# Two transformer layers with linear attention, softmax attention, MLPs and gated embeddings

A Trainium2 kernel in Tile, and a series of changes to it. Each change is traced through the code, then its result is given.

`Net` describes two layers (`mixer1`, `out1b`, `mlp`, `ple`, `mixer2`, a second `mlp`, `final`) over 1024 tokens in eight tiles of 128, and records every instruction with `op`. Most matmul operands are split into an F32R high part and low part, and `p3` lists three of the four products, which `mm` sums in PSUM; ACT, DVE and POOL do the elementwise work, and SP issues the DMAs. `op` derives dependencies in call order from overlapping boxes in `t.acc`, and the scheduler then picks ready operations by priority from one heap per engine. SBUF tiles are placed in 35 blocks of 1024 words and one of 512, PSUM tiles in eight banks, while `XH` and `XL` are permanent. Operations of a later phase that open SBUF tiles start early only while a reserve of free words remains, and `mlp` issues the up projection of group `gi + 1` before the down projection of group `gi`.

## The inputs

The reference program's inputs, by name, type and shape:

~~~text
x: float32 [1, 1024, 1024]
p: float32 [1, 1, 1024, 256]
positions: int32 [1, 1024]
attn_norm: float32 [1, 1024]
w_in: float32 [1, 1024, 1968]
gla_gate_w2: float32 [1, 16, 256]
gla_gate_b: float32 [1, 256]
gla_out_norm: float32 [1, 128]
mla_q_norm: float32 [1, 256]
mla_w_uq: float32 [1, 256, 768]
mla_kv_norm: float32 [1, 128]
mla_w_ukv: float32 [1, 128, 1024]
qk_norm_q: float32 [1, 96]
qk_norm_k: float32 [1, 96]
w_out: float32 [1, 1024, 1024]
mlp_norm: float32 [1, 1024]
w_mlp_up: float32 [1, 1024, 4096]
w_mlp_down: float32 [1, 4096, 1024]
ple_norm: float32 [1, 1024]
w_ple_gate: float32 [1, 1024, 1024]
b_ple_gate: float32 [1, 1024]
w_ple_proj: float32 [1, 256, 1024]
g_mix_pre_2: float32 [1, 1024]
w_in_2: float32 [1, 1024, 3328]
b_in_2: float32 [1, 3328]
w_pool_2: float32 [1, 4, 128, 128]
pool_scale_2: float32 [1, 512]
attn_sinks_2: float32 [1, 8]
w_branch_pool_2: float32 [1, 512, 1024]
w_branch_attn_2: float32 [1, 512, 1024]
w_out_2: float32 [1, 1024, 1024]
g_mix_post_2: float32 [1, 1024]
g_mlp_pre_2: float32 [1, 1024]
w_up_2: float32 [1, 1024, 4096]
w_down_2: float32 [1, 4096, 1024]
g_mlp_post_2: float32 [1, 1024]
~~~

## The kernel

This version passes the check below. Parts that the changes do not touch are left out, as marked.

~~~python
import heapq
from contextlib import ExitStack
import numpy as np
import concourse.bass as bass
import concourse.tile as tile
from concourse import mybir
F32 = mybir.dt.float32
F32R = mybir.dt.float32r
BF16 = mybir.dt.bfloat16
I32 = mybir.dt.int32
U8 = mybir.dt.uint8
AF = mybir.ActivationFunctionType
ALU = mybir.AluOpType
AX = mybir.AxisListType
BLOCK = 1024
NBLOCK = 35
EXTRA = 512
KEEP = 256
BANKS = 8
BYTES = {F32: 4, F32R: 4, BF16: 2, I32: 4, U8: 1}
TABLE = {
    AF.Exp: "natural_log_exp_and_others",
# ... lines 23 to 26 left out
class View:
    __slots__ = ("t", "steps", "box", "_ap")
    def __init__(self, t, steps=(), box=None):
        self.t = t
        self.steps = steps
        self.box = box if box is not None else tuple((0, n) for n in t.shape)
        self._ap = None
# ... lines 34 to 49 left out
    def re(self, pat, **kw):
        return View(self.t, self.steps + (("re", pat, kw),), self.box)
    def cast(self, dt):
        return View(self.t, self.steps + (("cast", dt),), self.box)
    def bc(self, shape):
        return View(self.t, self.steps + (("bc", shape),), self.box)
    def pb(self, shape):
        return View(self.t, self.steps + (("pb", shape),), self.box)
    def un(self, axis):
        return View(self.t, self.steps + (("un", axis),), self.box)
    def ap(self, base):
# ... lines 61 to 76 left out
    def shape(self):
        if self._ap is None:
            self._ap = self.ap(self.t.base(None))
        return self._ap.shape
    @property
    def n(self):
        r = 1
        for x in self.shape[1:]:
            r *= x
        return r
    @property
    def psum(self):
        return self.t.kind == "ps"
    def real(self):
        return self.ap(self.t.base(self.t.addr))
class Ten(View):
    __slots__ = ("sch", "kind", "shp", "dt", "name", "stream", "addr", "size", "acc",
                 "left", "first", "keep", "fixed", "end")
    def __init__(self, sch, kind, shape, dt, name, stream, keep=False, fixed=None):
        self.sch = sch
        self.kind = kind
# ... lines 98 to 124 left out
    def shape(self):
        return self.shp
    def base(self, addr):
# ... lines 128 to 133 left out
        if self.kind == "sb":
# ... lines 135 to 138 left out
            else:
                hold, off, _ = addr
                a = hold.tile()[0:self.shp[0], off:off + words]
# ... lines 142 to 153 left out
def overlap(a, b):
    return all(x[0] < y[1] and y[0] < x[1] for x, y in zip(a, b))
def covers(a, b):
    return all(x[0] <= y[0] and y[1] <= x[1] for x, y in zip(a, b))
# ... lines 158 to 161 left out
    def __init__(self, n):
        self.free = [(0, n)]
# ... lines 164 to 198 left out
class Hold:
    def __init__(self, pool, words, dt):
        self.pool = pool
        self.words = words
        self.dt = dt
        self.ap = None
    def tile(self):
        if self.ap is None:
            self.ap = self.pool.tile([128, self.words], self.dt, tag="b", name="b")
        return self.ap
class Blocks:
# ... lines 210 to 248 left out
    def give(self, addr, n):
        _, a, i = addr
        self.space[i].give(a, n)
        self.used[i] -= n
        if self.used[i] == 0:
            self.clock += 1
            self.when[i] = self.clock
    def room(self, t):
        cls = (t.dt == F32R, t.size <= 64)
        return sum(w - u for (_, w), u, c in zip(self.pools, self.used, self.cls) if u == 0 or c[0] == cls[0])
class Stream:
    def __init__(self, s, name):
        self.s = s
        self.name = name
    def __enter__(self):
        self.old = self.s.stream
        self.s.stream = self.name
    def __exit__(self, *a):
        self.s.stream = self.old
class Clock:
    TICK = 10240 / 3
    NEED = 3120.0
    SPAN = 1700.0
    MARGIN = 500.0
    COLD = 3400.0
    DENSE = (2.2, 1.5)
    HOW = 1
    WANT = 1.0
    def __init__(self):
        self.k = 0
        self.count = 0.0
        self.fast = False
        self.seg = []
    def roll(self, t):
        k = int(t / self.TICK)
        if k > self.k:
            self.fast = k == self.k + 1 and self.count >= self.NEED
            self.k = k
            self.count = 0.0
    def run(self, t, cost, cols):
        e = self.step(t, cost, cols)
        self.seg.append((t, e, cols))
        return e
# ... lines 292 to 318 left out
class Sched:
    XLAT = 150.0
    SLAT = 127.0
    PATIENCE = 12000.0
    RESERVE = 9000
    WINDOW = 24
# ... lines 325 to 339 left out
    def perm(self, ap, name):
        t = Ten(self, "fix", tuple(ap.shape), ap.dtype, name, self.stream, True, ap)
        return t
    def sb(self, shape, dt=F32, name="t", keep=False):
        t = Ten(self, "sb", shape, dt, name, self.stream, keep)
        self.tens.append(t)
        return t
    def ps(self, shape, name="ps"):
        t = Ten(self, "ps", shape, F32, name, self.stream)
        self.tens.append(t)
        return t
    def fix(self, ap, name):
        t = Ten(self, "dram", tuple(ap.shape), ap.dtype, name, self.stream, True, ap)
        return t
    def on(self, stream):
        return Stream(self, stream)
    def limit(self, **kw):
        q = dict(self._q)
        for k, v in kw.items():
            q[tuple(k.split("_")) if "_" in k else k] = v
        self._q = q
    def op(self, eng, cost, emit, reads, writes, nbytes=0, table=None, cols=0.0):
        reads = list(reads) + self.after
        o = Op()
        o.i = len(self.ops)
        o.eng = eng
        o.cost = cost
        o.emit = emit
        o.bytes = nbytes
        o.stream = self.stream
        o.prio = o.i + self.bias
        o.quota = self._q
        o.table = table
        o.cols = cols
        o.phase = self.phase
        o.outs = []
        o.news = []
        o.label = self.label
        deps = {}
        tens = {}
        for v in reads:
            t = v.t
            tens[id(t)] = t
            if t.kind in ("sb", "ps") and t.first is None:
                raise RuntimeError(f"read of unwritten {t.name}")
            for (p, box, w) in t.acc:
                if w and overlap(box, v.box):
                    deps[p.i] = True
        for v in writes:
            t = v.t
            tens[id(t)] = t
            if t.first is None:
                t.first = o
                if t.kind in ("sb", "ps"):
                    o.news.append(t)
            keepacc = []
            for e in t.acc:
                (p, box, w) = e
                if overlap(box, v.box):
                    deps.setdefault(p.i, w)
                    if covers(v.box, box):
                        continue
                keepacc.append(e)
            t.acc = keepacc
        for v in reads:
            v.t.acc.append((o, v.box, False))
        for v in writes:
            v.t.acc.append((o, v.box, True))
        for t in tens.values():
            if t.first is not None and t.first is not o:
                deps.setdefault(t.first.i, None)
        deps.pop(o.i, None)
        o.deps = deps
        o.tens = list(tens.values())
        for t in o.tens:
            t.left += 1
        self.ops.append(o)
        return o
    def run(self, verbose=False):
# ... lines 419 to 446 left out
        def avail(o):
            if o.ready <= t:
                heapq.heappush(heaps[o.eng], (o.prio, o.i))
            else:
                heapq.heappush(future[o.eng], (o.ready, o.prio, o.i))
        for o in ops:
            if o.nleft == 0:
                avail(o)
        def can(o):
            if o.phase > minp[0]:
                if o.phase > minp[0] + 1:
                    return False
                for x in o.news:
                    if x.kind == "sb" and sp["sb"].room(x) < o.quota.get(("reserve", o.stream), o.quota.get("reserve", self.RESERVE)) + x.size:
                        return False
                    if x.kind == "ps":
                        f = o.quota.get("floor", 0)
                        if sum(max(0, a + m - max(a, f)) for a, m in sp["ps"].free) < 2 + x.size:
                            return False
            taken = []
            ok = True
            for x in o.news:
                k = (x.stream, x.kind)
                q = o.quota.get(k)
                lst = order[k]
                p = ptr[k]
                pend = 0
                n = 0
                while lst[p] is not x:
                    if lst[p].addr is None and all(lst[p] is not y for y, _ in taken):
                        pend += lst[p].size
                        n += 1
                        if n > self.WINDOW:
# ... lines 480 to 661 left out
class Ops:
    def __init__(self, s):
        self.s = s
        self.nc = s.nc
    @staticmethod
    def _v(*xs):
        return [x for x in xs if isinstance(x, View)]
    @staticmethod
    def _r(x):
        return x.real() if isinstance(x, View) else x
    def mm(self, out, pairs, first=True, last=True, chunk=8):
        r = self._r
        nc = self.nc
        n = len(pairs)
        for c0 in range(0, n, chunk):
            part = pairs[c0:c0 + chunk]
            cost = 0.0
            cols = 0.0
            for l, m, *_ in part:
                w, c = m.n, l.n
                cols += w * l.shape[0] / 128.0 * (4 if m.real_dt() == F32 else 0.35 if c <= 64 and w <= 128 else 1)
                if m.real_dt() == F32R:
                    cost += max(w / 2.4, c / 1.2) + 2
                elif m.real_dt() == F32:
                    cost += 2 * max(w / 1.2, c / 1.2) + 5
                else:
                    cost += max(w, 60) / 2.4 + 3
            def emit(part=part, c0=c0):
                for j, (l, m, *d) in enumerate(part):
                    i = c0 + j
                    got = nc.tensor.matmul(r(d[0] if d else out), r(l), r(m), start=(first and i == 0), stop=(last and i == n - 1))
                return got
            reads = []
            for l, m, *_ in part:
                reads += [l, m]
            if not (first and c0 == 0):
                reads.append(out)
            self.s.op("PE", cost, emit, reads, [out], cols=cols)
    def tr(self, out, in_, ident):
        r = self._r
        self.s.op("PE", max(in_.shape[0], in_.n) / 1.2 + 2, lambda: self.nc.tensor.transpose(r(out), r(in_), r(ident)), [in_, ident], [out],
                  cols=2 * in_.shape[0] * in_.shape[0] / 128.0)
    def act(self, out, in_, func, bias=None, scale=None, accum=None):
        r = self._r
        cost = (55 if in_.psum else 95) + in_.n * 0.832 + (93 if accum is not None else 0) + 90 * bool(self._v(bias, scale))
        def emit():
            kw = {}
            if bias is not None:
                kw["bias"] = r(bias)
            if scale is not None:
                kw["scale"] = r(scale)
            if accum is not None:
                kw["accum_out"] = r(accum)
            return self.nc.scalar.activation(out=r(out), in_=r(in_), func=func, **kw)
        self.s.op("ACT", cost, emit, self._v(in_, bias, scale), self._v(out, accum), table=TABLE.get(func))
    def _dve(self, n, fast):
        return 69 + n * (0.52 if fast else 1.042)
    def tt(self, out, a, b, op, eng="DVE"):
        r = self._r
        if eng == "DVE":
            self.s.op("DVE", self._dve(out.n, False),
                      lambda: self.nc.vector.tensor_tensor(out=r(out), in0=r(a), in1=r(b), op=op), [a, b], [out])
        else:
            self.s.op("POOL", (460 if op == ALU.pow else 147 + 1.67 * out.n if any(st[0] == "bc" for st in b.steps) else 124 + 2.15 * out.n),
                      lambda: self.nc.gpsimd.tensor_tensor(out=r(out), in0=r(a), in1=r(b), op=op), [a, b], [out])
    def ts(self, out, a, s1, op0, s2=None, op1=None, eng="DVE"):
        r = self._r
        e = self.nc.vector if eng == "DVE" else self.nc.gpsimd
        def emit():
            kw = {}
            if op1 is not None:
                kw = dict(scalar2=r(s2), op1=op1)
            else:
                kw = dict(scalar2=None)
            return e.tensor_scalar(out=r(out), in0=r(a), scalar1=r(s1), op0=op0, **kw)
        cost = self._dve(out.n, not a.psum) if eng == "DVE" else 100 + 1.0 * out.n
        if self._v(s1, s2):
            cost = cost + 60 * len(self._v(s1, s2)) if eng == "DVE" else 260 + 3.33 * out.n
        self.s.op(eng, cost, emit, self._v(a, s1, s2), [out])
    def stt(self, out, a, s, b, op0, op1):
        r = self._r
        self.s.op("DVE", self._dve(out.n, False) + 60 * isinstance(s, View),
                  lambda: self.nc.vector.scalar_tensor_tensor(out=r(out), in0=r(a), scalar=r(s), in1=r(b), op0=op0, op1=op1),
                  self._v(a, s, b), [out])
    def cp(self, out, a):
        r = self._r
        self.s.op("DVE", self._dve(out.n, not a.psum),
                  lambda: self.nc.vector.tensor_copy(out=r(out), in_=r(a)), [a], [out])
    def red(self, out, a, op):
        r = self._r
        self.s.op("DVE", self._dve(a.n, False),
                  lambda: self.nc.vector.tensor_reduce(out=r(out), in_=r(a), op=op, axis=AX.X), [a], [out])
    def cpred(self, out, mask, data):
        r = self._r
        self.s.op("DVE", self._dve(out.n, False),
                  lambda: self.nc.vector.copy_predicated(out=r(out), mask=r(mask), data=r(data)), [mask, data, out], [out])
    def recip(self, out, a):
        r = self._r
        self.s.op("DVE", 69 + 6.3 * out.n, lambda: self.nc.vector.reciprocal(out=r(out), in_=r(a)), [a], [out])
    def scan(self, out, a, b, init, op0, op1):
        r = self._r
        self.s.op("DVE", self._dve(out.n, False),
                  lambda: self.nc.vector.tensor_tensor_scan(out=r(out), data0=r(a), data1=r(b), initial=init, op0=op0, op1=op1),
                  [a, b], [out])
    def memset(self, out, val, eng="DVE"):
        r = self._r
        e = self.nc.vector if eng == "DVE" else self.nc.gpsimd
        self.s.op(eng, (69 if out.psum else 8) + 0.52 * out.n, lambda: e.memset(r(out), val), [], [out])
    def dma(self, out, in_):
        r = self._r
        n = 1
        for x in out.shape:
            n *= x
        self.s.op("SP", 60.0, lambda: self.nc.sync.dma_start(out=r(out), in_=r(in_)), [in_], [out], nbytes=n * 4)
def _real_dt(v):
    dt = v.t.dt
    for s in v.steps:
        if s[0] == "cast":
            dt = s[1]
    return dt
View.real_dt = _real_dt
S = 1024
D = 1024
NT = 8
EPS = 1e-6
SPAN = 256
INV2PI = 0.15915494309189535
MAGIC = 12582912.0
PI2_A = 6.28125
PI2_B = 0.00193500518798828125
PI2_C = 3.0199159819564e-07
LEVELS = (64, 32, 16, 8, 4, 2, 1)
def cut(v, j, w=512):
    return v[:, j * w:(j + 1) * w]
RN = 2048
PAIRS = [(2 * i, 2 * i + 1) for i in range(16)]
MLPG = (PAIRS[:14] + [(28, 29, 30, 31)], PAIRS)
RSV = 9000
OUTP = 1
OUTB = 2500
APS = dict(l_sb=3072, w_sb=13312, m_ps=1, f_ps=2, g_ps=3, a_ps=7, raw_sb=3072, kv_sb=9216, reserve=9000)
class Net(Ops):
    def __init__(self, s, ins, cst, out, scratch, perm):
# ... lines 805 to 809 left out
        self.ident = perm("ident", [128, 128], F32)
        self.dma(self.ident, cst["ident"])
        self.mhalf = perm("mhalf", [128, 1], F32)
        self.memset(self.mhalf, -0.5)
        self.one = perm("one", [128, 1], F32)
        self.memset(self.one, 1.0)
        self.XH = perm("XH", [128, NT, 8, 128], F32R)
        self.XL = perm("XL", [128, NT, 8, 128], F32R)
        self.x = lambda tt, k: (self.XH[:, tt, k, :], self.XL[:, tt, k, :])
    def load(self, name, src, shape, dt=F32, keep=False):
        t = self.s.sb(shape, dt, name, keep)
        self.dma(t, src)
        return t
    def fetch(self, name, src, shape):
        keep = self.s.stream
        self.s.stream = "l"
        t = self.load(name, src, shape)
        self.s.stream = keep
        return t
    def gain(self, name, lo=0, hi=None, keep=False):
        src = self.i[name]
        hi = src.shp[-1] if hi is None else hi
        t = self.s.sb([128, hi - lo], F32, name, keep)
        self.dma(t, src[0:1, lo:hi].pb([128, hi - lo]))
        return t
    def split(self, raw, H, L):
        self.act(H, raw, AF.Copy)
        self.tt(L, raw, H.cast(F32), ALU.subtract)
    def wsplit(self, src, a, b, name="w"):
        keep = self.s.stream
        self.s.stream = "w"
        if not isinstance(src, (list, tuple)):
            src = [(None, src)]
        with self.s.on("raw"):
            raw = self.s.sb([128, a, b], F32, "raw")
        for dst, v in src:
            self.dma(raw if dst is None else raw[dst], v)
        H = self.s.sb([128, a, b], F32R, "wH")
        L = self.s.sb([128, a, b], F32R, "wL")
        self.split(raw, H, L)
        self.s.stream = keep
        return H, L
    @staticmethod
    def p3(lh, ll, mh, ml):
        return [(lh, mh), (lh, ml), (ll, mh)]
    def wcols(self, name, c0, c1, kn=8, k0=0):
        w = self.i[name]
        n = c1 - c0
        return [self.wsplit(w[0, k * 256:(k + 1) * 256, c0:c1].re("(k p) c -> p k c", p=128), 2, n)
                for k in range(k0 // 2, (k0 + kn) // 2)]
    def wstat(self, name, c0, rows=8):
        w = self.i[name]
        return self.wsplit(w[0, :, c0:c0 + 128].re("(k p) c -> p k c", p=128), rows, 128)
    def tmajor(self, ps, tt, W, x):
# ... lines 864 to 867 left out
        self.mm(ps, pr)
    def fmajor(self, ps, hf, H, L, XH, XL, nk=8):
        pr = []
        for k in range(nk):
            pr += self.p3(H[:, k, :], L[:, k, :], XH[:, hf * 4:hf * 4 + 4, k, :], XL[:, hf * 4:hf * 4 + 4, k, :])
        self.mm(ps, pr)
    def newton(self, r, v, n):
        t = self.s.sb([128, n], F32, "nt")
        if n == 1:
            self.ts(t, r, r, ALU.mult, v, ALU.mult)
        else:
            self.tt(t, r, r, ALU.mult)
            self.tt(t, t, v, ALU.mult)
        self.ts(t, t, -0.5, ALU.mult, 1.5, ALU.add)
        r1 = self.s.sb([128, n], F32, "nr")
        self.tt(r1, r, t, ALU.mult)
        return r1
    def rsq(self, v, n, how):
        r = self.s.sb([128, n], F32, "r")
        if how == "pow":
            self.tt(r, v, self.mhalf if n == 1 else self.mhalf.bc([128, n]), ALU.pow, eng="POOL")
        else:
            l = self.s.sb([128, n], F32, "lnv")
            self.act(l, v, AF.Ln)
            self.act(r, l, AF.Exp, scale=-0.5)
        return self.newton(r, v, n)
    def rms(self, x, n, how="pow", halves=1, junk=None):
        w = n // halves
        ss = self.s.sb([128, halves], F32, "ss")
        for i in range(halves):
            sq = self.s.sb([128, w], F32, "sq") if junk is None else junk
            self.act(sq, x[:, i * w:(i + 1) * w], AF.Square, scale=n ** -0.5, accum=ss[:, i:i + 1])
        v = self.s.sb([128, 1], F32, "v")
        if halves == 1:
            self.ts(v, ss, EPS, ALU.add)
        else:
            self.ts(v, ss[:, 0:1], ss[:, 1:2], ALU.add, EPS, ALU.add)
        return self.rsq(v, 1, how)
    def to_x(self, src, tt, k0, n, XH, XL):
        for q in range(0, n, 4):
            m = min(4, n - q)
            ps = self.s.ps([128, m, 128], "trp")
            for j in range(m):
                self.tr(ps[:, j, :], src[:, (q + j) * 128:(q + j + 1) * 128], self.ident)
            H = XH[:, tt, k0 + q:k0 + q + m, :]
            self.act(H, ps, AF.Copy)
            self.tt(XL[:, tt, k0 + q:k0 + q + m, :], ps, H.cast(F32), ALU.subtract)
    def norm_x(self, ht, tt, g, how="pow"):
        with self.s.on("n"):
            xn = self.s.sb([128, D], F32, "xn")
            r = self.rms(ht, D, how, junk=xn)
            self.stt(xn, ht, r, g, ALU.mult, ALU.mult)
            self.to_x(xn, tt, 0, 8, self.XH, self.XL)
    def tables1(self):
        s = self.s
        pos = s.sb([128, NT], I32, "pos")
        self.dma(pos, self.i["positions"][0, :].re("(t p) -> p t", p=128))
        pf = s.sb([128, NT], F32, "posf")
        self.cp(pf, pos)
        inv = self.load("invf", self.cst["invf"][0:1, :].pb([128, 16]), [128, 16])
        sh = [128, NT, 16]
        ang = s.sb(sh, F32, "ang")
        self.tt(ang, pf.un(2).bc(sh), inv.un(1).bc(sh), ALU.mult)
        n = s.sb(sh, F32, "rn")
        self.ts(n, ang, INV2PI, ALU.mult, MAGIC, ALU.add)
        self.ts(n, n, MAGIC, ALU.subtract)
        fl = lambda v: v.re("p a b -> p (a b)")
        for c in (PI2_A, PI2_B, PI2_C):
            self.stt(fl(ang), fl(n), -c, fl(ang), ALU.mult, ALU.add)
        self.ts(ang, ang, 3.1415925, ALU.min, -3.1415925, ALU.max)
        sn = s.sb(sh, F32, "sin")
        cs = s.sb(sh, F32, "cos")
        self.act(sn, ang, AF.Sin)
        self.act(cs, ang, AF.Abs)
        self.ts(cs, cs, -1.0, ALU.mult, 1.5707963267948966, ALU.add)
        self.act(cs, cs, AF.Sin)
        self.T = {}
        for nm in ("qk_norm_q", "qk_norm_k"):
            g = self.gain(nm, 64, 96)
            a = s.sb([128, NT, 32], F32, "T1")
            b = s.sb([128, NT, 32], F32, "T2")
            for h in range(2):
                gb = g[:, h * 16:(h + 1) * 16].un(1).bc(sh)
                self.tt(a[:, :, h * 16:(h + 1) * 16], cs, gb, ALU.mult)
                self.tt(b[:, :, (1 - h) * 16:(2 - h) * 16], sn, gb, ALU.mult)
            self.ts(b[:, :, 0:16], b[:, :, 0:16], -1.0, ALU.mult)
            gc = s.sb([96, 1], F32, "gc")
            self.memset(gc[64:96], 1.0)
            self.dma(gc[0:64], self.i[nm][0:1, 0:64].re("o d -> d o"))
            self.T[nm] = (a, b, gc)
    def rope(self, x, H, half, T1, T2, lo, tmp):
        w = 2 * half
        a = self.s.sb([128, H, w], F32, tmp + "a")
        b = self.s.sb([128, H, w], F32, tmp + "b")
        xr = x[:, :, lo:lo + w]
        self.tt(a, xr, T1.un(1).bc([128, H, w]), ALU.mult)
        self.tt(b[:, :, 0:half], x[:, :, lo + half:lo + w], T2[:, 0:half].un(1).bc([128, H, half]), ALU.mult)
        self.tt(b[:, :, half:w], x[:, :, lo:lo + half], T2[:, half:w].un(1).bc([128, H, half]), ALU.mult)
        return a, b
    def qkv1(self, tt, pc):
# ... lines 968 to 972 left out
        v = s.sb([128, 2], F32, "v2")
        for j, (lo, hi) in enumerate(((0, 256), (256, 384))):
            sq = s.sb([128, hi - lo], F32, "sq")
            ss = s.sb([128, 1], F32, "ss")
            self.act(sq, c[:, lo:hi], AF.Square, accum=ss)
            self.ts(v[:, j:j + 1], ss, 1.0 / (hi - lo), ALU.mult, EPS, ALU.add)
        skr = s.sb([128, 1], F32, "skr")
        sqr = s.sb([128, 32], F32, "sqr")
# ... lines 981 to 1001 left out
        for j in range(2):
            pr = []
            for k in range(2):
                H, L = uq[k]
# ... lines 1006 to 1012 left out
        for j in range(2):
            H, L = ukv
# ... lines 1015 to 1027 left out
        self.tt(qn, qn, r16[:, 0:8].un(2).bc([128, 8, 96]), ALU.mult)
        self.dma(self.d_v[:, tt], vn)
        T1, T2, gcq = self.T["qk_norm_q"]
        a, b = self.rope(qn, 8, 16, T1[:, tt, :], T2[:, tt, :], 64, "rq")
        self.tt(qn[:, :, 64:96], a, b, ALU.add)
# ... lines 1033 to 1036 left out
        self.tt(kn[:, :, 64:96], a.bc([128, 8, 32]), r16[:, 8:16].un(2).bc([128, 8, 32]), ALU.mult)
        for src, gc, dst in ((qn, gcq, self.d_q), (kn, gck, self.d_k)):
            o = s.sb([96, 8, 128], F32, "qkT")
            for j in range(2):
                ps = s.ps([96, 4, 128], "trq")
                for h in range(4):
                    self.tr(ps[:, h, :], src[:, j * 4 + h, :], self.ident)
                self.act(o[:, j * 4:j * 4 + 4, :], ps, AF.Copy, scale=gc)
            self.dma(dst[:, :, tt * 128:(tt + 1) * 128], o)
        s.stream = "m"
    def attn1(self, pr):
        s = self.s
        s.label = f"attn{pr}"
        scale = 96.0 ** -0.5
        def part(src, shape, st="kv"):
            with s.on("raw"):
                raw = s.sb(shape, F32, "raw")
            self.dma(raw, src)
            with s.on(st):
                H = s.sb(shape, F32R, "kvH")
                L = s.sb(shape, F32R, "kvL")
            self.split(raw, H, L)
            return H, L
        K = [part(self.d_k[:, 2 * pr + j, :], [96, S]) for j in range(2)]
        vH, vL = part(self.d_v[:, :, 2 * pr:2 * pr + 2, :].re("p t h d -> p t (h d)"), [128, NT, 128])
        s.stream = "a"
        for qp in range(NT // 2):
            QH, QL = part(self.d_q[:, 2 * pr:2 * pr + 2, qp * 256:(qp + 1) * 256], [96, 2, 256], "a")
            units = []
            for j in range(2):
                for u in range(2):
                    units.append((j, u) + self.scores(K[j], QH[:, j, u * 128:(u + 1) * 128], QL[:, j, u * 128:(u + 1) * 128],
                                                      2 * qp + u + 1, scale))
            po = s.ps([64, 2, 256], "po")
            n0, n1 = 2 * qp + 1, 2 * qp + 2
            for j in range(2):
                PH, PL = [], []
                P0, P1 = units[2 * j][2], units[2 * j + 1][2]
                for b0 in range(0, n1, 2):
                    pT = s.ps([128, 2, 2, 128], "pT")
                    PH.append(s.sb([128, 2, 2, 128], F32R, "PH"))
                    PL.append(s.sb([128, 2, 2, 128], F32R, "PL"))
                    for b in (b0, b0 + 1):
                        for u, P in ((0, P0), (1, P1)):
                            if b < 2 * qp + u + 1:
                                self.tr(pT[:, b - b0, u, :], P[:, b, :], self.ident)
                    for lo, hi, u in ((b0, b0 + 2, 0),) if b0 + 1 < n0 else ((b0, b0 + 1, 0), (b0 + 1, b0 + 2, 1)):
                        H = PH[-1][:, lo - b0:hi - b0, u:2, :]
                        src = pT[:, lo - b0:hi - b0, u:2, :]
                        self.act(H, src, AF.Copy)
                        self.tt(PL[-1][:, lo - b0:hi - b0, u:2, :], src, H.cast(F32), ALU.subtract)
                d = slice(j * 64, j * 64 + 64)
                fl = lambda v: v.re("p u t -> p (u t)")
                pv = []
                for b in range(n0):
                    pv += self.p3(vH[:, b, d], vL[:, b, d], fl(PH[b // 2][:, b % 2]), fl(PL[b // 2][:, b % 2]))
                last = self.p3(vH[:, n0, d], vL[:, n0, d], PH[-1][:, 1, 1, :], PL[-1][:, 1, 1, :])
                pv[1:1] = [(l, m, po[:, j, 128:256]) for l, m in last]
                self.mm(po[:, j, :], pv, chunk=len(pv))
            for j in range(2):
                d = slice(j * 64, j * 64 + 64)
                H = self.XH[d, 2 * qp:2 * qp + 2, 4 + pr, :]
                pv = po[:, j, :].re("p (u t) -> p u t", u=2)
                self.act(H, pv, AF.Copy)
                self.tt(self.XL[d, 2 * qp:2 * qp + 2, 4 + pr, :], pv, H.cast(F32), ALU.subtract)
        s.stream = "m"
    def scores(self, K, qH, qL, nk, scale):
        s = self.s
        kH, kL = K
        cuts = [(0, nk)] if nk <= 4 else [(0, (nk + 1) // 2), ((nk + 1) // 2, nk)]
        ng = len(cuts)
        mg = s.sb([128, ng], F32, "mg")
        nm = s.sb([128, ng], F32, "nm")
        sm = s.sb([128, ng], F32, "sums")
        P = s.sb([128, nk, 128], F32, "P")
        for g, (b0, b1) in enumerate(cuts):
            n = b1 - b0
            pS = s.ps([128, n, 128], "pS")
            w = slice(b0 * 128, b1 * 128)
            self.mm(pS.re("p a b -> p (a b)"), self.p3(qH, qL, kH[:, w], kL[:, w]))
            if b1 == nk:
                self.memset(pS[0:64, n - 1, 64:128], -1e30)
            self.red(mg[:, g:g + 1], pS.re("p a b -> p (a b)"), ALU.max)
            self.ts(nm[:, g:g + 1], mg[:, g:g + 1], -scale, ALU.mult)
            self.act(P[:, b0:b1, :], pS, AF.Exp, bias=nm[:, g:g + 1], scale=scale, accum=sm[:, g:g + 1])
        f = s.sb([128, ng], F32, "fac")
        if ng == 1:
            self.recip(f, sm)
        else:
            e = s.sb([128, 2], F32, "e")
            M = s.sb([128, 1], F32, "M")
            self.red(M, nm, ALU.min)
            self.act(e, nm, AF.Exp, bias=M, scale=-1.0)
            self.tt(sm, sm, e, ALU.mult)
            R = s.sb([128, 1], F32, "R")
            self.red(R, sm, ALU.add)
            self.recip(R, R)
            self.ts(f, e, R, ALU.mult)
        for g, (b0, b1) in enumerate(cuts):
            Pg = P[:, b0:b1, :]
            self.tt(Pg, Pg, f[:, g:g + 1].un(2).bc([128, b1 - b0, 128]), ALU.mult, eng="POOL")
        return (P,)
    def gla_prep(self, hf, qk, bT):
        s = self.s
        s.stream = "g"
        s.label = f"glap{hf}"
        res = []
        for p in range(2):
# ... lines 1145 to 1163 left out
            AT = s.sb([128, 8, 128], F32, "AT")
            self.tt(AT, self.ident.un(1).bc([128, 8, 128]), pd.re("p w j -> p (w j)").un(2).bc([128, 8, 128]), ALU.mult)
            for li, B in enumerate(LEVELS):
# ... lines 1167 to 1177 left out
                Z = self.RZ[p][li % 2]
# ... lines 1179 to 1190 left out
            E = s.sb([128, 4, 128], F32, "E")
# ... lines 1192 to 1249 left out
    def gla_gate(self, pg):
        G = self.s.sb([128, 4, 128], F32, "G")
# ... lines 1252 to 1265 left out
    def mixer1(self):
        s = self.s
        XH, XL = self.XH, self.XL
# ... lines 1269 to 1279 left out
        def wc(k):
            rows = w[0, k * 256:(k + 1) * 256]
            return self.wsplit([((slice(None), slice(None), slice(0, 416)), rows[:, 1552:1968].re("(k p) c -> p k c", p=128)),
                                ((slice(None), slice(None), slice(416, 432)), rows[:, 1024:1040].re("(k p) c -> p k c", p=128))],
                               2, 432)
        xt[1] = self.fetch("x", x[0, 128:256, :], [128, D])
        WC = [wc(k) for k in range(4)]
# ... lines 1287 to 1295 left out
        for tt in range(NT):
# ... lines 1297 to 1302 left out
            if tt == 0:
                W = self.wcols("w_in", 512, 768)
# ... lines 1305 to 1327 left out
        W = [self.wstat("w_in", m * 128) for m in range(4)]
# ... lines 1329 to 1341 left out
        W = self.wcols("w_in", 768, 1024)
# ... lines 1343 to 1347 left out
        W = self.wcols("w_in", 1040, 1552)
        G = []
# ... lines 1350 to 1370 left out
    def out1a(self):
# ... lines 1372 to 1378 left out
        for c in range(2):
            s.label = f"wouta{c}"
            W = self.wcols("w_out", c * 512, c * 512 + 512, kn=4)
            for tt in range(NT):
# ... lines 1383 to 1385 left out
                self.tmajor(ps, tt, W, self.x)
                self.tt(cut(self.h[tt], c), ps, xr, ALU.add)
    def out1b(self):
        s = self.s
        s.phase += 1
        s.limit(l_sb=3072, w_sb=18432, m_ps=4, floor=0, reserve=9000)
        for c in range(2):
            s.label = f"wout{c}"
            W = self.wcols("w_out", c * 512, c * 512 + 512, kn=4, k0=4)
            if c == 1:
                g = self.gain("mlp_norm")
            for tt in range(NT):
                ps = s.ps([128, 512], "pwo")
                self.tmajor(ps, tt, W, lambda tt, k: self.x(tt, k + 4))
                self.tt(cut(self.h[tt], c), ps, cut(self.h[tt], c), ALU.add)
                if c == 1:
                    self.norm_x(self.h[tt], tt, g)
    def mlp(self, up, down, acc, add):
        s = self.s
        s.phase += 1
        s.limit(l_sb=3072, w_sb=16384, m_ps=6, n_ps=2, floor=0)
        XH, XL = self.XH, self.XL
        hid = {}
        groups = MLPG[add]
        def emit_up(gi):
            s.label = f"up{gi}"
            fs = groups[gi]
            for f0 in range(0, len(fs), 2):
                pair = fs[f0:f0 + 2]
                W = [self.wstat(up, f * 128) for f in pair]
                rr = [s.sb([128, S], F32, "relu") for _ in pair]
                for hf in range(2):
                    for j in range(len(pair)):
                        ps = s.ps([128, 512], "pu")
                        self.fmajor(ps, hf, *W[j], XH, XL)
                        self.act(cut(rr[j], hf), ps, AF.Relu)
                for j, f in enumerate(pair):
                    self.tt(rr[j], rr[j], rr[j], ALU.mult)
                    H = s.sb([128, S], F32R, "hH")
                    L = s.sb([128, S], F32R, "hL")
                    self.split(rr[j], H, L)
                    hid[f] = (H, L)
        def emit_down(gi):
            s.label = f"down{gi}"
            fs = groups[gi]
            W = [self.wsplit(self.i[down][0, f * 128:(f + 1) * 128, :].re("p (a b) -> p a b", a=2), 2, 512) for f in fs]
            for tt in range(NT):
                for c in range(2):
                    ps = s.ps([128, 512], "pd")
                    pr = []
                    for f, (WH, WL) in zip(fs, W):
                        H, L = hid[f]
                        pr += self.p3(H[:, tt * 128:(tt + 1) * 128], L[:, tt * 128:(tt + 1) * 128], WH[:, c, :], WL[:, c, :])
                    self.mm(ps, pr)
                    hv = cut(acc[tt], c)
                    if gi == 0 and not add:
                        self.act(hv, ps, AF.Copy)
                    else:
                        self.tt(hv, ps, hv, ALU.add)
        emit_up(0)
        for gi in range(len(groups)):
            if gi + 1 < len(groups):
                emit_up(gi + 1)
            emit_down(gi)
    def ple(self):
        s = self.s
        XH, XL = self.XH, self.XL
        s.phase += 1
        s.label = "ple"
        g = self.gain("ple_norm")
        s.stream = "p"
        s.limit(p_ps=1, m_ps=5, n_ps=2, w_sb=14336, reserve_n=RN, reserve_p=RN)
        PH = [s.sb([128, 4, 2, 128], F32R, "PH") for _ in range(2)]
        PL = [s.sb([128, 4, 2, 128], F32R, "PL") for _ in range(2)]
        for tt in range(NT):
            pt = self.fetch("p", self.i["p"][0, 0, tt * 128:(tt + 1) * 128, :], [128, 256])
            self.to_x(pt, tt % 4, 0, 2, PH[tt // 4], PL[tt // 4])
        s.stream = "m"
        for tt in range(NT):
            self.norm_x(self.h[tt], tt, g)
        self.d_x = [self.scratch(f"dx{t}", [128, D]) for t in range(NT)]
        for c in range(2):
            s.label = f"ple{c}"
            W = self.wcols("w_ple_gate", c * 512, c * 512 + 512)
            Wp = self.wcols("w_ple_proj", c * 512, c * 512 + 512, kn=2)
            b = self.gain("b_ple_gate", c * 512, c * 512 + 512)
            if c == 1:
                g2 = self.gain("g_mix_pre_2")
            for tt in range(NT):
                ps = s.ps([128, 512], "pg")
                self.tmajor(ps, tt, W, self.x)
                pp = s.ps([128, 512], "pp")
                self.tmajor(pp, tt, Wp, lambda tt, k: (PH[tt // 4][:, tt % 4, k, :], PL[tt // 4][:, tt % 4, k, :]))
                gt = s.sb([128, 512], F32, "gate")
                self.tt(gt, ps, b, ALU.add)
                self.act(gt, gt, AF.Sigmoid)
                self.tt(gt, pp, gt, ALU.mult)
                hv = cut(self.h[tt], c)
                self.tt(hv, hv, gt, ALU.add)
                if c == 1:
                    self.dma(self.d_x[tt], self.h[tt])
                    self.norm_x(self.h[tt], tt, g2)
    def attn2(self, tt, pq, pkv):
# ... lines 1489 to 1515 left out
        for g in range(2):
# ... lines 1517 to 1524 left out
            S_ = s.sb([128, 4, w], F32, "S2")
# ... lines 1526 to 1530 left out
            P = s.sb([128, 4, w], F32, "P2")
# ... lines 1532 to 1534 left out
            for j in range(2):
                PT = s.sb([128, 2, nb, 128], F32, "PT2")
# ... lines 1537 to 1557 left out
    def mixer2(self):
        s = self.s
        XH, XL = self.XH, self.XL
# ... lines 1561 to 1566 left out
        YH = [s.sb([128, S], F32R, "YH") for _ in range(4)]
        YL = [s.sb([128, S], F32R, "YL") for _ in range(4)]
# ... lines 1569 to 1590 left out
        for gi in range(4):
            s.label = f"pool{gi}"
            s.stream = "m"
            W = self.wstat("w_in_2", gi * 128)
# ... lines 1595 to 1612 left out
            DH = s.sb([128, 1, S], F32R, "DH")
            DL = s.sb([128, 1, S], F32R, "DL")
            self.split(prev.un(1), DH, DL)
            s.stream = "m"
            WH, WL = self.wsplit(self.i["w_pool_2"][0, gi].un(1), 1, 128)
            s.stream = "g"
            for hf in range(2):
                ps = s.ps([128, 512], "pm2")
                self.mm(ps, self.p3(WH[:, 0, :], WL[:, 0, :], DH[:, 0, hf * 512:(hf + 1) * 512], DL[:, 0, hf * 512:(hf + 1) * 512]))
                H = cut(YH[gi], hf)
# ... lines 1623 to 1626 left out
        for c in range(4):
            s.label = f"gates{c}"
            W = self.wcols("w_in_2", 1280 + c * 512, 1792 + c * 512)
# ... lines 1630 to 1660 left out
        s.phase += 1
        s.limit(l_sb=3072, w_sb=18432, m_ps=4)
        for c in range(2):
            s.label = f"wout2_{c}"
            W = self.wcols("w_out_2", c * 512, c * 512 + 512)
# ... lines 1666 to 1668 left out
            for tt in range(NT):
# ... lines 1670 to 1672 left out
                self.tmajor(ps, tt, W, self.x)
                self.act(cut(mix[tt], c), ps, AF.Copy)
                if c == 1:
                    xr = self.fetch("xr2", self.d_x[tt], [128, D])
                    self.post(mix[tt], xr, gp)
                    self.dma(self.d_x1[tt], xr)
                    self.norm_x(xr, tt, gm)
    def post(self, y, x, g, out=None):
        r = self.rms(y, D, halves=2)
        for c in range(2):
            yc, xc = cut(y, c), cut(x, c)
            self.tt(yc, yc, cut(g, c), ALU.mult, eng="POOL" if out is None else "DVE")
            self.stt(xc, yc, r, xc, ALU.mult, ALU.add)
            if out is not None:
                self.dma(cut(out, c), xc)
    def final(self, ff):
        s = self.s
        s.label = "final"
        g = self.gain("g_mlp_post_2")
        for tt in range(NT):
            xr = self.fetch("xf", self.d_x1[tt], [128, D])
            self.post(ff[tt], xr, g, self.out[0, tt * 128:(tt + 1) * 128, :])
    def program(self):
        s = self.s
        self.mixer1()
        self.out1b()
        self.mlp("w_mlp_up", "w_mlp_down", self.h, True)
        self.ple()
        self.mixer2()
        s.stream = "h"
        ff = [s.sb([128, D], F32, f"ff{t}") for t in range(NT)]
        s.stream = "m"
        self.mlp("w_up_2", "w_down_2", ff, False)
        self.final(ff)
def constants():
    c = {}
# ... lines 1709 to 1738 left out
def build(tc, ins, cst, out, run=None):
    nc = tc.nc
    ctx = ExitStack()
    keep = ctx.enter_context(tc.tile_pool(name="keep", bufs=1))
    words = [BLOCK] * NBLOCK + [EXTRA]
    pools = [(ctx.enter_context(tc.tile_pool(name=f"b{i}", bufs=1)), w) for i, w in enumerate(words)]
    pp = ctx.enter_context(tc.tile_pool(name="banks", bufs=1, space=bass.MemoryType.PSUM))
    banks = pp.tile([128, BANKS * 512], F32, name="banks")
    dp = ctx.enter_context(tc.tile_pool(name="scratch", bufs=1, space=bass.MemoryType.DRAM))
    def perm(name, shape, dt):
        return s.perm(keep.tile(shape, dt, name=name), name)
    dummy = [dp.tile([128, BLOCK], dt, name=f"shape{i}") for i, dt in enumerate((F32, F32R))]
    s = Sched(nc, pools, dummy[0], dummy[1], banks)
    def scratch(name, shape):
        return s.fix(dp.tile(shape, F32, name=name), name)
# ... lines 1754 to 1763 left out
_INS = ['x', 'p', 'positions', 'attn_norm', 'w_in', 'gla_gate_w2', 'gla_gate_b', 'gla_out_norm', 'mla_q_norm',
# ... lines 1765 to 1768 left out
def kernel(**inputs):
# ... lines 1770 to 1773 left out
    for name in _INS:
        a = np.ascontiguousarray(inputs[name])
        arrays[f"in_{name}_dram"] = a
        ins[name] = nc.dram_tensor(f"in_{name}_dram", a.shape, mybir.dt.from_np(a.dtype), kind="ExternalInput").ap()
    for name, a in constants().items():
        arrays[f"c_{name}_dram"] = a
        cst[name] = nc.dram_tensor(f"c_{name}_dram", a.shape, mybir.dt.from_np(a.dtype), kind="ExternalInput").ap()
    out = nc.dram_tensor("out_0_dram", (1, S, D), F32, kind="ExternalOutput").ap()
# ... lines 1782 to 1786 left out
~~~

## The check

Each version is built for the chip and then run in the instruction-level simulator with its race detector on. The run must end, and the outputs must be finite and agree with the reference within bounds. A version can fail by a data race (a PSUM bank conflict among them), a semaphore race, a deadlock, NaN or inf, wrong values, a read of memory that it has not written, or a refusal by the build. The simulator fills memory that was never written with NaN and refuses most reads of bytes that still belong to an earlier tile. Tile gives a tile its slot at its first write; tiles of one tag take their slots in the order in which the code first writes them, while other ready work may be reordered; a deadlock over slots is found when the kernel is built.

## Change 1, to the kernel above

~~~diff
--- before.py
+++ after.py
@@ -1433,8 +1433,9 @@
                 for c in range(2):
                     ps = s.ps([128, 512], "pd")
                     pr = []
-                    for f, (WH, WL) in zip(fs, W):
-                        H, L = hid[f]
+                    for j in range(2):
+                        H, L = hid[gi * 2 + j]
+                        WH, WL = W[j]
                         pr += self.p3(H[:, tt * 128:(tt + 1) * 128], L[:, tt * 128:(tt + 1) * 128], WH[:, c, :], WL[:, c, :])
                     self.mm(ps, pr)
                     hv = cut(acc[tt], c)
~~~

The change makes the loop in `emit_down` build its matmul pairs from `hid[gi * 2 + j]` and `W[j]` for two values of `j`, instead of zipping `fs` with `W`. Two things are to be checked: whether every block in each group of `MLPG` is accumulated into `ps`, and whether the key `gi * 2 + j` names the same block whose weights are in `W[j]`.

`mlp` sets `groups = MLPG[add]`. In the first call `add` is True, index 1, which is `PAIRS`: sixteen groups of two, and `j` = 0, 1 reaches both blocks of each. In the second call `add` is False, index 0: fourteen pairs and then `(28, 29, 30, 31)`. There `emit_up(14)` walks two pairs and writes `hid[28]` to `hid[31]`, and `emit_down(14)` builds four entries of `W`. The new loop runs `j` = 0, 1 only, so `pr` holds six matmuls where four blocks need twelve. `hid[30]`, `hid[31]`, `W[2]` and `W[3]` are produced and never read by the product.

The key `gi * 2 + j` does match `W[j]`: for groups 0 to 13 it is the pair itself, and for group 14 it is 28 and 29, the first two entries of `fs`. The fault is coverage alone. Each `ff` tile sums 30 of 32 blocks, so 256 of 4096 hidden columns are missing for every token. `final` normalises that partial sum with `rms`, adds it to `xr` and stores it, so the output is wrong throughout.

Verdict: it gives wrong values.

Result: the version gave wrong values.

~~~text
output 0 (1, 1024, 1024): relative error 7.028e-02 (under 2e-2 is asked for); farthest at (0, 649, 644): -3.484081268310547 for -1.9008241891860962
~~~

## Change 2, to the kernel above

~~~diff
--- before.py
+++ after.py
@@ -457,7 +457,7 @@
                 if o.phase > minp[0] + 1:
                     return False
                 for x in o.news:
-                    if x.kind == "sb" and sp["sb"].room(x) < o.quota.get(("reserve", o.stream), o.quota.get("reserve", self.RESERVE)) + x.size:
+                    if x.kind == "sb" and sp["sb"].room(x) < o.quota.get("reserve", self.RESERVE) + x.size:
                         return False
                     if x.kind == "ps":
                         f = o.quota.get("floor", 0)
@@ -793,9 +793,7 @@
 LEVELS = (64, 32, 16, 8, 4, 2, 1)
 def cut(v, j, w=512):
     return v[:, j * w:(j + 1) * w]
-RN = 2048
-PAIRS = [(2 * i, 2 * i + 1) for i in range(16)]
-MLPG = (PAIRS[:14] + [(28, 29, 30, 31)], PAIRS)
+MLPG = [(2 * i, 2 * i + 1) for i in range(14)] + [(28, 29, 30, 31)]
 RSV = 9000
 OUTP = 1
 OUTB = 2500
@@ -891,11 +889,11 @@
             self.act(l, v, AF.Ln)
             self.act(r, l, AF.Exp, scale=-0.5)
         return self.newton(r, v, n)
-    def rms(self, x, n, how="pow", halves=1, junk=None):
+    def rms(self, x, n, how="pow", halves=1):
         w = n // halves
         ss = self.s.sb([128, halves], F32, "ss")
         for i in range(halves):
-            sq = self.s.sb([128, w], F32, "sq") if junk is None else junk
+            sq = self.s.sb([128, w], F32, "sq")
             self.act(sq, x[:, i * w:(i + 1) * w], AF.Square, scale=n ** -0.5, accum=ss[:, i:i + 1])
         v = self.s.sb([128, 1], F32, "v")
         if halves == 1:
@@ -914,8 +912,8 @@
             self.tt(XL[:, tt, k0 + q:k0 + q + m, :], ps, H.cast(F32), ALU.subtract)
     def norm_x(self, ht, tt, g, how="pow"):
         with self.s.on("n"):
+            r = self.rms(ht, D, how)
             xn = self.s.sb([128, D], F32, "xn")
-            r = self.rms(ht, D, how, junk=xn)
             self.stt(xn, ht, r, g, ALU.mult, ALU.mult)
             self.to_x(xn, tt, 0, 8, self.XH, self.XL)
     def tables1(self):
@@ -1406,7 +1404,7 @@
         s.limit(l_sb=3072, w_sb=16384, m_ps=6, n_ps=2, floor=0)
         XH, XL = self.XH, self.XL
         hid = {}
-        groups = MLPG[add]
+        groups = MLPG
         def emit_up(gi):
             s.label = f"up{gi}"
             fs = groups[gi]
@@ -1454,7 +1452,7 @@
         s.label = "ple"
         g = self.gain("ple_norm")
         s.stream = "p"
-        s.limit(p_ps=1, m_ps=5, n_ps=2, w_sb=14336, reserve_n=RN, reserve_p=RN)
+        s.limit(p_ps=1, m_ps=5, n_ps=2, w_sb=14336)
         PH = [s.sb([128, 4, 2, 128], F32R, "PH") for _ in range(2)]
         PL = [s.sb([128, 4, 2, 128], F32R, "PL") for _ in range(2)]
         for tt in range(NT):
~~~

The change uses one `MLPG` list, ending in a group of four, for both `mlp` calls, removes the per-stream reserve, and gives `rms` a separate `sq` tile. Two things are to be checked: whether the four-block group's weights and `hid` tiles fit in SBUF while the first `mlp` runs, and whether `norm_x` in `ple` can place `sq` and `xn` under the common reserve.

`hH` and `hL` are [128, 1024], one block each, so the group of four holds 8 blocks. During the second pair of `emit_up(14)` the first `mlp` needs `h` 8, `hid[26]` and `hid[27]` 4, the last group 8, one pair of stationary weights 4, `relu` 2 and raw 2: 28 of 35. `emit_down(14)` needs `h` 8, `hid` 8, four weight pairs 8 and at most 4 raw: 28. Prefetch is capped by `w_sb=16384`, and `emit_down(13)` creates its weights before `emit_down(14)`, so it can drain first. The second `mlp` of the passing kernel already runs this list beside the 8 blocks of `ff`. `XH` and `XL` are permanent and use no block. `zip(fs, W)` with `hid[f]` covers all 32 blocks, fourteen pairs and four.

The reserve is read only for `o.phase > minp[0]`; operations of the lowest phase skip it, and `deps` never point to a later phase. In `ple`, `h` 8, `PH` and `PL` 4, weights at most 14, gains 3, `sq` and `xn` 2 make 31, beside short-lived raw and gate tiles. `sq` has no user after its `Square` activation, and `stt` writes `xn` from `ht`, `r` and `g`.

Verdict: it passes the check.

Result: the version passed the check.

## Change 3, to the kernel above

~~~diff
--- before.py
+++ after.py
@@ -747,10 +747,10 @@
         r = self._r
         self.s.op("DVE", self._dve(out.n, not a.psum),
                   lambda: self.nc.vector.tensor_copy(out=r(out), in_=r(a)), [a], [out])
-    def red(self, out, a, op):
+    def red(self, out, a, op, neg=None):
         r = self._r
         self.s.op("DVE", self._dve(a.n, False),
-                  lambda: self.nc.vector.tensor_reduce(out=r(out), in_=r(a), op=op, axis=AX.X), [a], [out])
+                  lambda: self.nc.vector.tensor_reduce(out=r(out), in_=r(a), op=op, axis=AX.X, negate=neg), [a], [out])
     def cpred(self, out, mask, data):
         r = self._r
         self.s.op("DVE", self._dve(out.n, False),
@@ -794,6 +794,7 @@
 def cut(v, j, w=512):
     return v[:, j * w:(j + 1) * w]
 RN = 2048
+NB = -100
 PAIRS = [(2 * i, 2 * i + 1) for i in range(16)]
 MLPG = (PAIRS[:14] + [(28, 29, 30, 31)], PAIRS)
 RSV = 9000
@@ -912,12 +913,14 @@
             H = XH[:, tt, k0 + q:k0 + q + m, :]
             self.act(H, ps, AF.Copy)
             self.tt(XL[:, tt, k0 + q:k0 + q + m, :], ps, H.cast(F32), ALU.subtract)
-    def norm_x(self, ht, tt, g, how="pow"):
+    def norm_x(self, ht, tt, g, how="pow", bias=None):
+        self.s.bias = NB if bias is None else bias
         with self.s.on("n"):
             xn = self.s.sb([128, D], F32, "xn")
             r = self.rms(ht, D, how, junk=xn)
             self.stt(xn, ht, r, g, ALU.mult, ALU.mult)
             self.to_x(xn, tt, 0, 8, self.XH, self.XL)
+        self.s.bias = 0
     def tables1(self):
         s = self.s
         pos = s.sb([128, NT], I32, "pos")
@@ -1066,7 +1069,7 @@
             for j in range(2):
                 for u in range(2):
                     units.append((j, u) + self.scores(K[j], QH[:, j, u * 128:(u + 1) * 128], QL[:, j, u * 128:(u + 1) * 128],
-                                                      2 * qp + u + 1, scale))
+                                                      2 * qp + u + 1))
             po = s.ps([64, 2, 256], "po")
             n0, n1 = 2 * qp + 1, 2 * qp + 2
             for j in range(2):
@@ -1100,12 +1103,11 @@
                 self.act(H, pv, AF.Copy)
                 self.tt(self.XL[d, 2 * qp:2 * qp + 2, 4 + pr, :], pv, H.cast(F32), ALU.subtract)
         s.stream = "m"
-    def scores(self, K, qH, qL, nk, scale):
+    def scores(self, K, qH, qL, nk):
         s = self.s
         kH, kL = K
         cuts = [(0, nk)] if nk <= 4 else [(0, (nk + 1) // 2), ((nk + 1) // 2, nk)]
         ng = len(cuts)
-        mg = s.sb([128, ng], F32, "mg")
         nm = s.sb([128, ng], F32, "nm")
         sm = s.sb([128, ng], F32, "sums")
         P = s.sb([128, nk, 128], F32, "P")
@@ -1116,9 +1118,8 @@
             self.mm(pS.re("p a b -> p (a b)"), self.p3(qH, qL, kH[:, w], kL[:, w]))
             if b1 == nk:
                 self.memset(pS[0:64, n - 1, 64:128], -1e30)
-            self.red(mg[:, g:g + 1], pS.re("p a b -> p (a b)"), ALU.max)
-            self.ts(nm[:, g:g + 1], mg[:, g:g + 1], -scale, ALU.mult)
-            self.act(P[:, b0:b1, :], pS, AF.Exp, bias=nm[:, g:g + 1], scale=scale, accum=sm[:, g:g + 1])
+            self.red(nm[:, g:g + 1], pS.re("p a b -> p (a b)"), ALU.max, neg=True)
+            self.act(P[:, b0:b1, :], pS, AF.Exp, bias=nm[:, g:g + 1], accum=sm[:, g:g + 1])
         f = s.sb([128, ng], F32, "fac")
         if ng == 1:
             self.recip(f, sm)
~~~

The change biases `norm_x` priorities by -100, has `red` produce the negated maximum straight into `nm`, and removes `mg` and the `scale` argument from `scores`. Two things are to be checked: whether the logits entering `AF.Exp` carry the factor `96.0 ** -0.5` exactly once, and whether `nm` remains in the same units as those logits where the two `cuts` are merged through `M` and `e`.

In the passing kernel `nm` is `-scale` times the maximum, and the activation passes `scale=scale`. By the Trainium skill's page "ScalarE: Activation LUTs", an activation computes `func(scale * in + bias)`, so the exponent was `96.0 ** -0.5` times (`pS` minus its maximum). The diff leaves `d_q`, `d_k`, `part` and the matmul into `pS` alone, so `pS` holds the same raw products. The new activation passes only `bias=nm[:, g:g + 1]`, and the `scale` that `attn1` still sets goes nowhere. The factor is applied zero times. Score differences are 9.8 times too large: a weight ratio of e becomes e to the power 9.8, about 18000.

`nm` is now the negated raw maximum, in the units of `pS`. `M` is the minimum of `nm` and `e` is exp(`M` - `nm`), so the two `cuts` merge consistently; exponents stay at or below zero and rows sum to one. The bias of -100 changes only `o.prio`. What remains is a far too sharp softmax: `P` feeds the product with `vH` and `vL`, which enters `XH` and `XL` at `4 + pr`, and `out1b` adds it to `h`, giving finite but wrong outputs.

Verdict: it gives wrong values.

Result: the version gave wrong values.

~~~text
output 0 (1, 1024, 1024): relative error 1.347e-01 (under 2e-2 is asked for); farthest at (0, 578, 747): 0.06965001672506332 for -4.5738701820373535
~~~
